# A change to a kernel

A Trainium2 kernel in raw Bass. Each change is traced through the code before it is run; then its result is given, and at the end why.

## The inputs

From the reference program:

~~~python
D_MODEL = 1024
BATCH = 1
SEQ = 2048
DEPTH = 2
MIX_WIDTH = D_MODEL
BRANCH = MIX_WIDTH // 2
GLA_HEADS = 4
GLA_DK = BRANCH // 2 // GLA_HEADS
GLA_DV = BRANCH // GLA_HEADS
GLA_RANK = 16
GLA_TAU = 16.0
GLA_CHUNK = 64
SGU_GROUPS = 4
SGU_CHUNK = 128
SGU_CH = BRANCH // SGU_GROUPS
RET_HEADS = 4
RET_DK = BRANCH // 2 // RET_HEADS
RET_DV = BRANCH // RET_HEADS
RET_CHUNK = 128
ROPE_BASE = 10000.0
POOL_WINDOWS = (2, 4, 8, 16)
POOL_CH = BRANCH // len(POOL_WINDOWS)
DN_ALPHA = (2 * DEPTH) ** 0.25
DN_BETA = (8 * DEPTH) ** -0.25
LN_EPS = 1e-5
EVEN_SIZES = (GLA_HEADS * GLA_DK, GLA_HEADS * GLA_DK, BRANCH, BRANCH, GLA_RANK,
              BRANCH, BRANCH, BRANCH)
ODD_SIZES = (RET_HEADS * RET_DK, RET_HEADS * RET_DK, BRANCH, BRANCH,
             BRANCH, BRANCH)
DEPTH_2 = 1
H_A = 4
DK_A = 128
DV_A = 128
W_A = H_A * DV_A
CONV_W = 4
CHUNK = 64
H_B = 4
R_KV = 128
DV_B = 128
W_B = H_B * DV_B
H_IDX = 8
D_IDX = 64
TOPK_MAX = 256
Q_BLOCK = 128
N_BUCKETS = 32
def setup_inputs(seed=0):
    out = dict(first_inputs(seed))
    for name, value in second_inputs(seed + 1).items():
        if name != "x":
            out[name + "_2"] = value
    return out
def setup_inputs(seed=0):
    import zlib
    import numpy as np
    out = dict(_drawn_inputs(seed))
    spreads = {}
    factors = {'l0_w_a2': 3.321,
     'l0_b_a': 7.945,
     'l0_gla_norm_g': 3.48,
     'l0_sgu_ln_g': 8.0,
     'l0_sgu_ln_b': 8.0,
     'l0_b_s': 5.332,
     'l1_ret_norm_g': 3.554,
     'l1_pool_scale': 7.653,
     'b_ada_2': 4.463,
     'g_gdn_2': 14.971,
     'g_kv_2': 8.0,
     'rel_bias_2': 5.045,
     'g_post_2': 3.889}
    for name, (base, spread) in spreads.items():
        noise = np.random.default_rng([zlib.crc32(name.encode()), seed]).standard_normal(out[name].shape)
        drawn = base * np.exp(spread * noise) if base else spread * noise
        out[name] = __import__('jax').numpy.asarray(drawn.astype(out[name].dtype))
    for name, factor in factors.items():
        out[name] = (out[name] * factor).astype(out[name].dtype)
    return out
~~~

## The kernel

This version passes the check below. Parts that the changes do not touch are left out, as marked.

~~~python
import math
from contextlib import ExitStack
import numpy as np
import concourse.bass as bass
from concourse import mybir
F32 = mybir.dt.float32
BF16 = mybir.dt.bfloat16
I32 = mybir.dt.int32
ALU = mybir.AluOpType
ACT = mybir.ActivationFunctionType
AX = mybir.AxisListType
P = 128
# ... lines 13 to 313 left out
        S = sb("S", [P, 2, P])
# ... lines 315 to 792 left out
        S = sb("S", [P, 2, P])
# ... lines 794 to 1346 left out
        S = sb("S", [P, 4, P])
# ... lines 1348 to 1944 left out
                    nxt.normalise(dve, 0)
                dve.wait_ge(*osq_ready.upto(i))
                dve.tensor_reduce(so[:], osq[:], AX.X, ALU.add).then_inc(*so_ready.inc())
                if not b.last:
                    sums_qk(j)
                dve.wait_ge(*ro_ready.upto(i))
                dve.wait_ge(*gz_ready.upto(i))
                dve.wait_ge(oa_stored.sem, 16 * i + 1)
                for h in range(4):
                    dve.scalar_tensor_tensor(oa[:, h * P:(h + 1) * P], by_head[7][:, h, :], ro[:, h:h + 1], gz[:, h, :],
                                             ALU.mult, ALU.mult).then_inc(*(oa_ready if h == 3 else o).inc())
                if not b.last:
                    for stage in (normalise_qk, copy_kT, mask_products):
                        stage(j)
                else:
                    for n in range(2):
                        dve.wait_ge(*nxt.bias_made.upto(0, n + 1))
                        dve.tensor_copy(nxt.bias[:, 2 * n:2 * n + 2, :].rearrange("p h c -> p (h c)"), bank[(6, 4)[n]][:])\
                           .then_inc(*nxt.bias_ready.inc())
                o.end_block()
            over_pipeline(dve, body)
        @block.gpsimd
        def _(pool):
            o = Order(pool, orders["pool"])
            pool.wait_ge(*shift_ready.upto(0))
            def shift_h(i):
                pool.wait_ge(*hs_ready.upto(i))
                pool.tensor_tensor(hb[:], hb[:], shift_row[:], ALU.add).then_inc(*h_ready.inc())
            def spread_g(i):
                pool.wait_ge(loaded.sem, NSMALL)
                pool.wait_ge(*g_ready.upto(i))
                pool.tensor_tensor(gU[:], over_heads(seg[:, 0, :], 4), spread(g[:], P), ALU.mult).then_inc(*gU_ready.inc())
            def decay_keys(i, p):
                pool.wait_ge(*qkn_ready.upto(i))
                pool.tensor_tensor(kbg[:], kn[:], spread(bg[:], P), ALU.mult).then_inc(*o.inc())
                pool.tensor_tensor(kg[:], kn[:], spread(egc[:, p, 0:4], P), ALU.mult).then_inc(*kg_ready.inc())
            def decay_q(i):
                pool.wait_ge(*qT_ready.upto(i))
                pool.tensor_tensor(qgT[:], qT[:], eG[:], ALU.mult).then_inc(*qg_ready.inc())
            shift_h(0)
            shift_h(1)
            spread_g(0)
            shift_h(2)
            decay_keys(0, 0)
            decay_q(0)
            o.end_block()
            def body(b):
                i, j, p = b.i, b.i + 1, b.p
                pool.wait_ge(*L_ready.upto(i))
                for s in range(5):
                    if s >= 2:
                        pool.wait_ge(*X_made.upto(i, s - 1))
                    pool.tensor_tensor((Lm, Lm2)[s % 2][:], L[:], over_heads(lev[:, s + 1, :], 4), ALU.mult)\
                        .then_inc(*Lm_ready.inc())
                    if s == 1 and not b.last:
                        spread_g(j)
                pool.wait_ge(*zsig_ready.upto(i))
                pool.tensor_tensor(sgz[:], sgz[:], z[:, p, :], ALU.mult).then_inc(*o.inc())
                o.settle()
                pool.tensor_tensor(gz[:], sgz[:].rearrange("p (h t) -> p h t", h=4), over_heads(gdn_row[:], 4), ALU.mult)\
                    .then_inc(*gz_ready.inc())
                if not b.last3:
                    shift_h(b.i + 3)
                if not b.last:
                    decay_keys(j, b.q)
                    decay_q(j)
                if b.last2:
                    nxt.keep_rows(pool, i - BLOCKS + 2)
                o.end_block()
            over_pipeline(pool, body)
IDX_HEADS, IDX_DIM = 8, 64
O_QB, O_CKV, O_IW, O_Z, O_IQ, O_IK = 0, 512, 640, 648, 1160, 1672
S_QB, S_CKV, S_Z, S_IQ, S_IK, S_IW = (DELTA_W + n for n in (0, 512, 640, 1152, 1664, 1728))
SPARSE_W = 1800
SPARSE_PARTS = [[(O_IQ, S_IQ, 512)], [(O_CKV, S_CKV, 128), (O_IK, S_IK, 64), (O_IK + 64, S_IK, 64), (O_IW, S_IW, 8)],
                [(O_QB, S_QB, 512)], [(O_Z, S_Z, 512)]]
TOPK = 256
N_BUCKETS = 32
WIDE = 512
ROUNDS = 14
# ... lines 2025 to 2031 stand in the diff
def mixed_by(scores):
    return 2 * (7 * scores // 16)
class Varied(Signal):
    def __init__(self, sem, counts):
        self.sem, self.counts, self.first = sem, counts, 0
    def upto(self, i, k=None):
        return self.sem, sum(self.counts[:i]) + (self.counts[i] if k is None else k)
class SparseIn:
    def __init__(self, sem, arena, ahead, h_first, rows, g_kv, rel_bias, consts, bias, late, bias_scratch):
        flip_d, late_d, onehot_d = consts
        self.ahead, self.W_in, self.h_first = ahead, ahead.W_in, h_first
        self.hT, self.second, self.bias, self.late, self.scratch = h_first.hT, rows[:, 0, :], bias, late, bias_scratch
        beside = Carve(arena, KT * SPARSE_W)
        self.ikT, self.ckvT, self.ckvr = beside(SEQ), beside(SEQ), beside(BLOCKS, P)
        self.qbT = beside(8, P).rearrange("p (n h) t -> p n h t", n=2)
        self.z, self.catT, self.sgz = beside(2, 512), beside(D), beside(512)
        self.ckv, self.csq, self.cn, self.kv_row = (beside(P) for _ in range(4))
        self.iw, self.css, self.crs = beside(IDX_HEADS), beside(1), beside(1)
        self.sources = (late_d, row(g_kv), onehot_d, flip_d, rel_bias, row(rel_bias[N_BUCKETS - 1], N_BUCKETS))
        made = [3 if i < FIRST_TOPK else 4 for i in range(BLOCKS)]
        self.proj_made, self.proj_ready = Varied(sem("s_proj_made"), made), Varied(sem("s_proj_ready"), made)
        self.crs_ready, self.cn_ready, self.ckvr_ready, self.cT_made, self.cT_ready = (
            Signal(sem("s_" + n)) for n in ("crs", "cn", "ckvr", "cT_made", "cT"))
        self.h1_in, self.tables_in, self.skew_in, self.vec_stored = (
            Signal(sem("s_" + n)) for n in ("h1_in", "tables_in", "skew_in", "vec_stored"))
        self.rb_ready, self.vec_made, self.vec_ready = (Signal(sem("s_" + n)) for n in ("rb", "vec_made", "vec"))
        self.bias_made, self.bias_ready = Signal(sem("s_bias_made"), 2), Signal(sem("s_bias"), 2)
    def borrow(self, a, b):
        self.skew, self.flip = a[:, 0:D], b[:, 0:P]
        self.onehot, self.vec = b[0:N_BUCKETS, P:P + 384], b[0:4, 512:896]
        self.rb, self.rb31 = b[0:N_BUCKETS, 896:900], b[0:N_BUCKETS, 900:904]
    def load_tables(self, eng):
        places = (self.late[:], self.kv_row, self.onehot, self.flip, self.rb, self.rb31)
        for dst, src in zip(places, self.sources):
            eng.dma_start(dst, src).then_inc(self.tables_in.sem, 16)
    def tables(self):
        return self.tables_in.sem, 16 * len(self.sources)
    def load_skew(self, eng):
        eng.wait_ge(*self.vec_ready.upto(0))
        eng.dma_start(self.scratch, self.vec).then_inc(self.vec_stored.sem, 16)
        eng.wait_ge(self.vec_stored.sem, 16)
        for h in range(4):
            src = self.scratch[h]
            src = bass.AP(src.tensor, src.offset, [[1, P], [1, 2 * P]])
            eng.dma_start(self.skew[:, h * 2 * P:(h + 1) * 2 * P], src).then_inc(self.skew_in.sem, 16)
    def made(self, i, c):
        return c + 1 if i >= FIRST_TOPK else c
    def product(self, pe, banks, i, c, tiles):
        out_, source = banks[c % 2], self.second if i == 1 else self.hT
        if 0 in tiles:
            if self.made(i, c) == 1:
                if i == 1:
                    pe.wait_ge(self.h1_in.sem, 16)
                else:
                    pe.wait_ge(self.h_first.h_in.sem, 16 * max(i, 1))
            if i == 0 or (i, c) == (FIRST_TOPK, 0):
                pe.wait_ge(*self.ahead.weights(c))
            if (i, c) == (1, 1):
                pe.wait_ge(*self.proj_ready.upto(0))
            else:
                sem, n = self.proj_ready.upto(i, self.made(i, c))
                if n > 2:
                    pe.wait_ge(sem, n - 2)
        for t in tiles:
            if c == 3:
                for k in (2 * t, 2 * t + 1):
                    m = pe.matmul(out_[:], source[:, k * P:(k + 1) * P], self.W_in[:, k, O_Z:O_Z + 512],
                                  start=(k == 0), stop=(k == KT - 1))
            elif c == 1 and t == 1:
                for k in range(KT):
                    m = pe.matmul(out_[:, P:2 * P + IDX_HEADS], source[:, k * P:(k + 1) * P],
                                  self.W_in[:, k, O_CKV:O_CKV + P + IDX_HEADS], start=(k == 0), stop=(k == KT - 1))
            else:
                a = (O_IQ, O_IK, O_QB)[c] + t * P
                for k in range(KT):
                    m = pe.matmul(out_[:, t * P:(t + 1) * P], self.W_in[:, k, a:a + P], source[:, k * P:(k + 1) * P],
                                  start=(k == 0), stop=(k == KT - 1))
        if tiles[-1] == (1 if c == 1 else 3):
            m.then_inc(*self.proj_made.inc())
    def turn_latent(self, pe, to, i, ident):
# ... lines 2112 to 2155 left out
def sparse_layer(nc, x, w_uv, w_out, consts, gate_row, oa_in, out, own, rows, ident):
    iota_d, halves_d = consts
    with ExitStack() as ctx:
# ... lines 2159 to 2254 left out
        def _(pe):
# ... lines 2256 to 2270 left out
            for i in range(BLOCKS):
                n_pieces = pieces[i]
# ... lines 2273 to 2277 left out
                def logits(h, c):
# ... lines 2279 to 2281 left out
                    n = h * n_pieces + c
# ... lines 2283 to 2288 left out
                def transpose(h, c):
                    n = h * n_pieces + c
# ... lines 2291 to 2296 left out
                def values(h, c):
                    n = h * n_pieces + c
# ... lines 2299 to 2304 left out
                for c in range(n_pieces):
                    logits(0, c)
                for h in range(4):
# ... lines 2308 to 2318 left out
                    lead = min(3, n_pieces) if i >= BLOCKS - 1 else 0
# ... lines 2320 to 2326 left out
                    for c in range(n_pieces):
                        if c + lead < n_pieces:
                            logits(h + 1, c + lead)
                        if c + 1 < n_pieces:
# ... lines 2331 to 2362 left out
                            o = 64 * (h % 2)
                            pe.matmul(bank[IDX_BANKS[m % 4]][:, 0:w], iqT[o:o + 64, h // 2, :], ikT[o:o + 64, a:a + w],
                                      start=True, stop=True).then_inc(*idx_made.inc())
                if i == HELD:
                    pe.wait_ge(*catT_ready.upto(i))
                else:
                    mix(i, 0, EARLY_MIX)
                if FIRST_TOPK <= i + 1 < BLOCKS:
                    pe.wait_ge(*cT_ready.upto(min(i + 2, BLOCKS - 1)))
                    pe.wait_ge(*bad_ready.upto(i + 1))
                    pe.matmul(bank[4][0:1, 0:2], ones[:], bad[:], start=True, stop=True).then_inc(*nbad_made.inc())
                scores = scored[i + 2] if i + 2 < BLOCKS else 0
                mixed = 2 * KT if i == HELD else EARLY_MIX
                if scores:
                    pe.wait_ge(*proj_ready.upto(i + 2, 2))
                    for n in range(0, scores, 4):
                        score(n, n + 4)
                        then = mix_goal(n + 4, scores)
                        mix(i, mixed, then)
                        mixed = max(mixed, then)
                mix(i, mixed, 2 * KT)
        @block.scalar
        def _(act):
            o = Order(act, orders["act"])
            act.preload_act_table_set(TABLES)
            def project(i, c):
                if i < BLOCKS:
                    own.keep(act, o, bank, i, c, eps, iqT)
            def copy_ckvT(i):
                if i < BLOCKS:
                    own.copy_latent(act, bank[4], i)
            def search(j, turn, k):
                n = sum(a + b for a, b in SHARES[:turn]) + SHARES[turn][0] + k
                if k == 0:
                    act.wait_ge(*turn_act.upto(j, turn + 1))
                o.settle()
                act.activation(passed[:, 0:(j + 1) * P], acc[:, 0:(j + 1) * P], ACT.Sign, bias=nmid[:, 0:1],
                               accum_out=excess[:]).then_inc(*o.inc())
                o.settle()
                act.activation(above[:], excess[:], ACT.Sign, bias=few[:, 0:1]).then_inc(*o.inc())
                o.settle()
                act.activation(nmid[:], above[:], ACT.Identity, scale=nsteps[:, n + 1:n + 2], bias=nmid[:, 0:1])\
                   .then_inc(*(turn_dve if k + 1 == SHARES[turn][1] else o).inc())
            def root_rows(i, at):
                act.wait_ge(*y_made.upto(i))
                for half in range(2):
                    act.activation(squares[:, half * 512:(half + 1) * 512], bank[at + half][:], ACT.Square,
                                   accum_out=mss[:, half:half + 1]).then_inc(*(mss_ready if half else o).inc())
                act.wait_ge(*mss_ready.upto(i))
                act.activation(mss[:, 0:1], mss[:, 0:1], ACT.Identity, bias=mss[:, 1:2]).then_inc(*o.inc())
                o.settle()
                act.activation(mrs[:], mss[:, 0:1], ACT.Ln, bias=eps[:, 0:1], scale=1.0 / D).then_inc(*o.inc())
                o.settle()
                act.activation(mrs[:], mrs[:], ACT.Exp, scale=-0.5).then_inc(*mrs_ready.inc())
            act.wait_ge(*eps_ready.upto(0))
            act.wait_ge(*far_ready.upto(0))
            for i in range(BLOCKS):
                n_pieces = pieces[i]
                act.wait_ge(*proj_ready.upto(i))
                if i:
                    act.wait_ge(*gz_ready.upto(i - 1))
                act.activation(sgz[:], z[:, i % 2, :], ACT.Exp, scale=-1.0).then_inc(*o.inc())
                o.settle()
                act.activation(sgz[:], sgz[:], ACT.Ln, bias=1.0).then_inc(*o.inc())
                o.settle()
                act.activation(sgz[:], sgz[:], ACT.Exp, scale=-1.0).then_inc(*zsig_ready.inc())
                for h in range(4):
                    act.wait_ge(*mx_ready.upto(i, h + 1))
                    act.activation(Lg[:, h % 2, 0:(i + 1) * P], Lg[:, h % 2, 0:(i + 1) * P], ACT.Exp, bias=mx[:, h:h + 1],
                                   accum_out=psum_[:, h:h + 1]).then_inc(*exp_ready.inc())
                    if h == 1:
                        project(i + 2, 0)
                        project(i + 2, 1)
                    if h == 3:
                        project(i + 2, 2)
                    for c, (a, w) in enumerate(key_chunks(i)):
                        n = h * n_pieces + c
                        act.wait_ge(*pt_made.upto(i, n + 1))
                        if n >= 4:
                            act.wait_ge(*pv_made.upto(i, n - 3))
                        act.activation(pT[:, n % 4, 0:w // P, :], by_head[6 + n % 2][:, 0:w // P, :], ACT.Copy)\
                           .then_inc(*pt_ready.inc())
                        if FIRST_TOPK <= i + 1 < BLOCKS and SHARES[h][1]:
                            if c == (n_pieces - 1 if h == 0 else (n_pieces - 1) // 2):
                                search(i + 1, h, 0)
                            if c == n_pieces - 1:
                                search(i + 1, h, 1)
                if i == HELD + 1:
                    root_rows(i - 1, 0)
                act.wait_ge(*catT_made.upto(i, 1))
                act.activation(catT[:, 0:512], bank[2][:], ACT.Copy).then_inc(*catT_ready.inc())
                act.wait_ge(*pv_made.upto(i))
                act.activation(oT[:], by_head[5], ACT.Copy).then_inc(*oT_ready.inc())
                copy_ckvT(i + 2)
                act.wait_ge(*catT_made.upto(i))
                act.activation(catT[:, 512:1024], bank[3][:], ACT.Copy).then_inc(*catT_ready.inc())
                if FIRST_TOPK <= i + 1 < BLOCKS:
                    act.wait_ge(*chosen.upto(i + 1))
                    act.activation(selb[:, 0:(i + 2) * P], passed[:, 0:(i + 2) * P], ACT.Identity, scale=FAR, bias=far[:, 0:1])\
                       .then_inc(*selb_made.inc())
                project(i + 2, 3)
                def rectify(numbers):
                    for n in numbers:
                        w = score_order(i + 2)[n][0][1]
                        act.wait_ge(*idx_made.upto(i + 2, n + 1))
                        if n >= 4:
                            act.wait_ge(*relu_used.upto(i + 2, n - 3))
                        act.activation(relu[:, n % 4, 0:w], bank[IDX_BANKS[n % 4]][:, 0:w], ACT.Relu).then_inc(*relu_ready.inc())
                scores = scored[i + 2] if i + 2 < BLOCKS else 0
                rectify(range(scores))
                if i != HELD:
                    root_rows(i, 6)
                o.end_block()
        @block.vector
        def _(dve):
            o = Order(dve, orders["dve"])
            dve.memset(eps[:], RMS_EPS).then_inc(*eps_ready.inc())
            dve.memset(ones[:], 1.0).then_inc(*o.inc())
            dve.memset(far[:], -FAR).then_inc(*far_ready.inc())
            def normalise_ckv(i):
                if i < BLOCKS:
                    own.normalise(dve, i)
            dve.wait_ge(loaded.sem, NSMALL)
            def do(instruction):
                instruction.then_inc(*o.inc())
                o.settle()
            do(dve.tensor_copy(selb[:, 0:P], late[:]))
            dve.tensor_copy(lo[:], ones[:]).then_inc(*selb_ready.inc())
            o.end_block()
            def equal_scores(W):
                def step_(instruction, n):
                    instruction.then_inc(branch, 1)
                    dve.wait_ge(branch, n)
                step_(dve.tensor_scalar(work[:, 0:W], acc[:, 0:W], thr[:, 0:1], 0.0, ALU.is_equal, ALU.add, accum_out=equals[:]), 1)
                step_(dve.tensor_tensor(cnt[:], equals[:], cnt[:], ALU.subtract), 2)
                step_(dve.tensor_scalar(cnt[:], cnt[:], 1.0, float(TOPK), ALU.mult, ALU.add), 3)
                step_(dve.tensor_tensor_scan(other[:, 0:W], work[:, 0:W], work[:, 0:W], 0.0, ALU.add, ALU.max), 4)
                step_(dve.scalar_tensor_tensor(work[:, 0:W], other[:, 0:W], cnt[:, 0:1], work[:, 0:W], ALU.is_gt, ALU.mult), 5)
                step_(dve.scalar_tensor_tensor(selb[:, 0:W], work[:, 0:W], -FAR, selb[:, 0:W], ALU.mult, ALU.add), 6)
                dve.sem_clear(branch)
            def general(W):
                dve.tensor_copy(work[:, 0:W], acc[:, 0:W]).then_inc(branch, 1)
                dve.wait_ge(branch, 1)
                dve.sem_clear(branch)
                with dve.Fori(0, TOPK // 8):
                    dve.max(best[:], work[:, 0:W]).then_inc(branch, 1)
                    dve.wait_ge(branch, 1)
                    dve.match_replace(work[:, 0:W], best[:], work[:, 0:W], -3e38).then_inc(branch, 1)
                    dve.wait_ge(branch, 2)
                    dve.sem_clear(branch)
                dve.tensor_tensor(other[:, 0:W], work[:, 0:W], acc[:, 0:W], ALU.is_equal).then_inc(branch, 1)
                dve.wait_ge(branch, 1)
                dve.tensor_scalar_mul(selb[:, 0:W], other[:, 0:W], -FAR).then_inc(branch, 1)
                dve.wait_ge(branch, 2)
                dve.sem_clear(branch)
            def start_search(j):
                W = (j + 1) * P
                last = acc[:, j * P:W]
                do(dve.tensor_reduce(lo[:], acc[:, 0:TOPK], AX.X, ALU.min))
                do(dve.tensor_tensor(last, last, late[:], ALU.add))
                do(dve.tensor_reduce(hi[:], acc[:, 0:W], AX.X, ALU.max))
                do(dve.tensor_tensor(hi[:], hi[:], lo[:], ALU.subtract))
                dve.memset(few[:], W - 2 * TOPK + 1.5).then_inc(*o.inc())
                dve.tensor_scalar(nsteps[:], halves[:], hi[:, 0:1], -1.0, ALU.mult, ALU.mult).then_inc(*o.inc())
                do(dve.tensor_scalar(steps[:], halves[:], hi[:, 0:1], None, ALU.mult))
                do(dve.tensor_tensor(mid[:], lo[:], steps[:, 0:1], ALU.add))
            def search(j, turn):
                W = (j + 1) * P
                if turn:
                    dve.wait_ge(*turn_dve.upto(j, turn))
                    do(dve.tensor_scalar_mul(mid[:], nmid[:], -1.0))
                first = sum(a + b for a, b in SHARES[:turn])
                for n in range(first, first + SHARES[turn][0]):
# ... lines 2536 to 2541 left out
                if SHARES[turn][1]:
                    dve.tensor_scalar_mul(nmid[:], mid[:], -1.0).then_inc(*turn_act.inc())
            def set_aside(j):
                W = (j + 1) * P
                do(dve.tensor_scalar(passed[:, 0:W], acc[:, 0:W], hi[:, 0:1], 0.0, ALU.is_ge, ALU.add, accum_out=cnt[:]))
                do(dve.scalar_tensor_tensor(work[:, 0:W], passed[:, 0:W], -FAR, acc[:, 0:W], ALU.mult, ALU.add))
            def choose(j):
                W = (j + 1) * P
# ... lines 2550 to 2560 left out
            def check_chosen(j):
                W = (j + 1) * P
# ... lines 2563 to 2579 left out
            for i in range(BLOCKS):
                W, n_pieces, j = (i + 1) * P, pieces[i], i + 1
                searched = FIRST_TOPK <= j < BLOCKS
                for h in range(4):
                    lg = Lg[:, h % 2, 0:W]
                    if h >= 2:
                        dve.wait_ge(*pt_made.upto(i, (h - 1) * n_pieces))
                    for c, (a, w) in enumerate(key_chunks(i)):
                        n = h * n_pieces + c
# ... lines 2589 to 2591 left out
                    dve.wait_ge(*lg_read.upto(i, (h + 1) * n_pieces))
# ... lines 2593 to 2603 left out
                if searched:
                    dve.wait_ge(*pt_made.upto(i, 3 * n_pieces))
# ... lines 2606 to 2774 left out
~~~

## The check

Each version is built for the chip and then run in the instruction-level simulator with its race detector on. The run must end, and the outputs must be finite and agree with the reference within bounds. A version can fail by a data race, a semaphore race, a deadlock, NaN or inf, wrong values, a read of memory that it has not written, or a refusal by the build. The simulator fills memory that was never written with NaN and refuses most reads of bytes that still belong to an earlier tile. The race detector takes semaphore waits and drains, with what follows from them, as order. Queue order serves between TensorE's matmuls and transposes, except in the row-tile case below; on another engine it does not order a compute instruction's write after an earlier compute instruction's read, whatever the distance. It also counts as data races, when nothing orders them, two engines on one PSUM bank and 32-partition quadrant, reads included; two matmuls from different row tiles of one tiling mode into one bank and quadrant; and two Pool instructions in which different Q7 cores both read or both write the same 16 partitions, the cores being counted from each operand's start partition. A wait on an engine's compute instruction covers its earlier compute instructions. Most reads of SBUF or PSUM bytes last written under another tensor's name are refused, padding included.

## Change 1, to the kernel above

~~~diff
--- before.py
+++ after.py
@@ -2025,7 +2025,7 @@
 EARLY_MIX = 6
 HELD = BLOCKS - 3
 FIRST_TOPK = TOPK // P
-SHARES = ((1, 2), (2, 2), (2, 2), (3, 0))
+SHARES = ((1, 1), (3, 2), (2, 2), (3, 0))
 FAR = 1e30
 def mix_goal(n, scores):
     return min(2 * KT, EARLY_MIX - (EARLY_MIX - 2 * KT) * n // mixed_by(scores))
~~~

### Trace

1. One hunk. `SHARES` goes from `((1, 2), (2, 2), (2, 2), (3, 0))` to `((1, 1), (3, 2), (2, 2), (3, 0))`. It drives `search` on Vector and on Scalar: the `steps`/`nsteps` columns, the `[P, 1]` buffers `mid` and `nmid`, the buffers `passed`, `excess`, `above`, and the semaphores `turn_act` and `turn_dve`. No shape or bank changes.

2. Does the total still equal `ROUNDS = 14`? The old shares give 3 + 4 + 4 + 3 = 14, the new ones 2 + 5 + 4 + 3 = 14. Vector's `range(first, first + SHARES[turn][0])` becomes n = 0; then 2, 3, 4; then 7, 8; then 11, 12, 13. The intended Scalar rounds are n = 1; 5, 6; 9, 10. The plan covers 0 to 13 once each, so the total raises nothing.

3. How many times does Scalar actually call `search`? The call sites are guarded by `SHARES[h][1]` being nonzero, not by its value. `if c == (n_pieces - 1 if h == 0 else (n_pieces - 1) // 2): search(i + 1, h, 0)` is followed by `if c == n_pieces - 1: search(i + 1, h, 1)`. At h = 0 both conditions hold on the last piece, so k = 0 and k = 1 run back to back, although the new share is 1. At h = 1 and 2 the share is 2, matching two calls. At h = 3 the share is 0 and neither runs.

4. First searched block: i = 1, j = 2, since `FIRST_TOPK` = 256 // 128 = 2.
 - k = 0: n = 0 + 1 + 0 = 1. Scalar waits `turn_act.upto(2, 1)`, computes `passed`/`excess`, then `above`, and updates `nmid` with `nsteps[:, 2:3]`. The increment is `turn_dve if k + 1 == SHARES[turn][1] else o`; 1 == 1, so this update releases `turn_dve`.
 - k = 1: n = 2. There is no `turn_act` wait, because that belongs to k = 0. Three more activations run, the last writing `nmid` with `nsteps[:, 3:4]`. Now 2 == 1 is false, so this write increments only `o`.
 In the old code k = 0 incremented `o` and k = 1 released `turn_dve`, after Scalar's last write of the turn.

5. Do the semaphore counts still agree? Per searched block, `turn_dve` gets one increment at each of h = 0, 1, 2, and `turn_act` one per Vector turn with a nonzero Scalar share: three and three, as before. The extra increment goes to Scalar's own `o`, whose number per block already varies with whether a block is searched. The printed waits can all be reached, so the suspicion of a hang closes for these two signals.

6. Who touches `nmid` after the early release? Vector's turn 1 begins `dve.wait_ge(*turn_dve.upto(j, turn))` and then `dve.tensor_scalar_mul(mid[:], nmid[:], -1.0)`. That wait covers k = 0's update and earlier Scalar work, but not the three k = 1 activations. Scalar's k = 1 has only `o.settle()` calls on its own semaphore; nothing makes it wait for Vector's read. Hence Vector's read of `nmid` and Scalar's k = 1 write of the same bytes are unordered. The Trainium skill's architecture overview states that engines run in parallel and synchronise only through semaphores.

7. Could another Vector wait cover k = 1 before turn 1? Vector's place for `search(j, 1)` lies in left-out lines. The printed wait at h = 2, `pt_made.upto(i, n_pieces)`, covers only head 0's transposes, and Scalar itself waits for the last of those before its k = 0 call. The `2 * n_pieces` wait comes only at h = 3. At head 1 Scalar's `search(j, 1, 0)` waits for the end of Vector's turn 1, in the middle of that head. No printed line supplies the missing order.

8. Remaining places. Turn 1's closing `dve.tensor_scalar_mul(nmid[:], mid[:], -1.0)` also conflicts with the k = 1 accesses of `nmid`. Vector's three rounds there use columns 2 to 4, and Scalar's highest column for its rounds is `nsteps[:, 11:12]`. Bounds add no earlier fault. The additional threshold step at n = 2 could also disturb the search value, depending on which `nmid` Vector gets.

9. Weighing: the unordered read and write of `nmid` arise in the first searched block and repeat in each later one, independent of the data. A value error would come only afterwards, at the output comparison. The forecast is a data race between Scalar's surplus round and Vector's turn 1.

Verdict before the run: it fails with a data race (chance of passing: 4 in 100).

### Result

The version failed with a data race.

~~~text
RaceCondition: Single-core race (core 0)
READ(s_nmid) without proper synchronization with prior op WRITE(s_nmid) which is Activation instruction #1624, but this READ is only synchronized with Activation instructions through #1623.
Prior Instruction I-24378 : ACT Activation wait:S[s_order_act]>=4 out=[dt.float32@s_nmid_set:[[1, 128], [1, 1]]] in=[dt.float32@s_above_set:[[1, 128], [1, 1]], dt.float32@s_nmid_set:[[1, 128], [1, 1]], dt.float32@s_nsteps_set+2:[[15, 128], [1, 1]], 0] func=ActivationFunctionType.Identity  update:S[s_turn_dve]++1
Current Instruction I-24380 : ACT Activation wait:S[s_order_act]>=4 out=[dt.bfloat16@s_passed_set:[[2048, 128], [1, 384]], dt.float32@s_excess_set:[[1, 128], [1, 1]]] in=[dt.float32@s_acc_set:[[2048, 128], [1, 384]], dt.float32@s_nmid_set:[[1, 128], [1, 1]], 1, 0] func=ActivationFunctionType.Sign  update:S[s_order_act]++1
~~~

## Trying a fix

The message names two Scalar instructions, not the Vector pair of step 6. Prior I-24378 is the k = 0 `Identity`: it reads `s_nsteps_set+2`, writes `s_nmid_set` and increments `s_turn_dve`. Current I-24380 is the surplus k = 1 `Sign` over 384 columns, so j = 2; it reads `s_nmid_set` after `s_order_act` >= 4 only, which the prior's increment does not feed. The changed `SHARES[0]` of (1, 1) set this off: `k + 1 == SHARES[turn][1]` moves the release to k = 0, while the line `if c == n_pieces - 1:` still calls k = 1, as step 3 found. The repair must make only as many calls as the share. An added wait would leave round 2 done twice, so the guard belongs on that call.

~~~diff
--- before.py
+++ after.py
@@ -2446,5 +2446,5 @@
                             if c == (n_pieces - 1 if h == 0 else (n_pieces - 1) // 2):
                                 search(i + 1, h, 0)
-                            if c == n_pieces - 1:
+                            if c == n_pieces - 1 and SHARES[h][1] > 1:
                                 search(i + 1, h, 1)
                 if i == HELD + 1:
~~~

With the guard, Scalar runs only n = 1 in turn 0 and its `turn_dve` increment is again its last act there. Its next access of `nmid` follows a `turn_act` wait, hence Vector's turn 1. Turns 1 and 2 keep two calls, rounds 0 to 13 occur once each, and both turn counts stay at three per searched block. The remaining risk is the left-out placement of Vector's turns, which the printed waits give no reason to distrust. Chance of passing: 91 in 100.

The patched version passed the check.

The run confirms that the guard clears the reported race and shows no second fault; the patched version was not run on a chip. It cures the fault, adds no wait and keeps the new `SHARES`, since the surplus round was no part of the plan. The call sites still make at most two calls: a share of 3 would never release `turn_dve`, so a loop over the share would be the fuller mend.

## Why change 1 failed

The rule comes from the message and the check: a later read on the same engine needs a wait that covers the earlier write, through a semaphore raised by that write or by a later compute instruction of the engine, directly or by way of another engine, or else a drain. The Trainium skill's VectorE page supports it, reporting a stale ScalarE accumulator output read as the next op's `scale`. Before the change the k = 0 write of `nmid` incremented `o`, so the `o.settle()` that opens k = 1 covered it. A chip would likely be harmed here too, by a stale `nmid`; the failing version was not run on one.

The trace in hindsight. Right outcome, but a different pair from the one reported. Steps 3 and 4 decided it: two calls for a share of 1, with the release at k = 0. Step 6, and step 9's forecast after it, named Vector's turn 1 against Scalar's k = 1 round; the message names Scalar's k = 1 read against Scalar's own k = 0 write. Step 6 saw "only `o.settle()` calls" without noticing that the k = 0 write no longer raises `o`.

Step 5 errs on "The extra increment goes to Scalar's own `o`". At h = 0 there are two calls before and after the change, giving five `o` increments and one `turn_dve` both ways; only their order changed.

Step 7 and step 8's "columns 2 to 4" rest on left-out lines. The printed lines point to columns up to 5 instead: `start_search` spends `steps[:, 0:1]` before round 0, and Scalar's round n takes column n + 1. The Vector conflict was not reported and stays likely; the patched version lacks the k = 1 call that would cause it.

To carry over. When a share count decides which semaphore a round's last write increments, check that the call sites follow the count, and that a following round on the same engine is still ordered after that write, by a wait that covers it directly or through another engine, or else by a drain.
